# A change to a kernel

A Trainium2 kernel in raw Bass. Each change is traced through the code before it is run; then its result is given, and at the end why.

## The inputs

From the reference program:

~~~python
D_MODEL = 1024
BATCH = 1
SEQ = 1024
DEPTH = 2
N_MIXERS = 2
N_ATTN_LAYERS = (DEPTH + 1) // 2
N_POOL_LAYERS = DEPTH // 2
N_HEADS = 8
HEAD_DIM = D_MODEL // (2 * N_HEADS)
V_DIM = 2 * HEAD_DIM
QK_WIDTH = 2 * N_HEADS * HEAD_DIM
ROT_DIM = HEAD_DIM // 4
ROPE_THETA = 500000.0
Q_BLOCK = 128
SUBLN_EPS = 1e-5
POOL_WINDOWS = (2, 4, 8, 16)
N_POOL_GROUPS = len(POOL_WINDOWS)
POOL_GROUP_DIM = D_MODEL // N_POOL_GROUPS
N_GROUPS = 4
EXPERTS_PER_GROUP = 8
N_EXPERTS = N_GROUPS * EXPERTS_PER_GROUP
TOP_K = 2
D_EXPERT = D_MODEL // 2
MOE_BLOCK = 128
ROUTER_BIAS_SCALE = 0.01
DEEPNORM_ALPHA = (2 * DEPTH) ** 0.25
DEEPNORM_BETA = (8 * DEPTH) ** -0.25
LN_EPS = 1e-5
CHUNK = 64
EPS = 1e-6
ROPE_THETA_2 = 10000.0
RET_HEADS = 4
RET_HEAD_DIM = 64
RET_WIDTH = RET_HEADS * RET_HEAD_DIM
MLA_HEADS = 8
MLA_NOPE = 64
MLA_ROPE = 32
MLA_V = 64
MLA_WIDTH = MLA_HEADS * MLA_V
MLA_Q_RANK = 256
MLA_KV_RANK = 128
GLA_HEADS = 4
GLA_DK = 32
GLA_DV = 64
GLA_KWIDTH = GLA_HEADS * GLA_DK
def setup_inputs(seed=0):
    out = dict(first_inputs(seed))
    for name, value in second_inputs(seed + 1).items():
        if name != "x":
            out[name + "_2"] = value
    return out
def setup_inputs(seed=0):
    import zlib
    import numpy as np
    out = dict(_drawn_inputs(seed))
    spreads = {}
    factors = {'attn_lk1': 3.566,
     'attn_lq2': 4.2,
     'attn_sub_g': 4.379,
     'pool_scale': 6.112,
     'moe_b_grp_router': 6.973,
     'moe_b_exp_router': 5.045,
     'norm_w_2': 6.9,
     'ada_b_2': 2.87,
     'mla_q_norm_2': 8.0,
     'w_uq_2': 2.723,
     'mla_kv_norm_2': 8.0,
     'gla_b_g2_2': 8.0,
     'gla_norm_2': 8.0,
     'final_norm_2': 2.874}
    for name, (base, spread) in spreads.items():
        noise = np.random.default_rng([zlib.crc32(name.encode()), seed]).standard_normal(out[name].shape)
        drawn = base * np.exp(spread * noise) if base else spread * noise
        out[name] = jnp.asarray(drawn.astype(out[name].dtype))
    for name, factor in factors.items():
        out[name] = (out[name] * factor).astype(out[name].dtype)
    return out
~~~

## The kernel

This version passes the check below. Parts that the changes do not touch are left out, as marked.

~~~python
import math
from contextlib import ExitStack
import numpy as np
import concourse.bass as bass
from concourse import mybir
F32 = mybir.dt.float32
F32R = mybir.dt.float32r
I32 = mybir.dt.int32
ALU = mybir.AluOpType
ACT = mybir.ActivationFunctionType
AX = mybir.AxisListType
P = 128
SEQ = 1024
D = 1024
TILES = SEQ // P
KC = D // P
HALF = 512
HEADS = 8
HD = 64
VD = 2 * HD
QKV = 3 * D
# ... lines 22 to 31 left out
BLOCKS = EXPERTS + OVER
BCOLS = BLOCKS + 2
POOL_WINDOWS = (2, 4, 8, 16)
PG = D // len(POOL_WINDOWS)
RH, RD = 4, 64
# ... lines 37 to 48 left out
NCHUNK = 6
CW = IN_COLS // NCHUNK
def constant_parts():
# ... lines 52 to 69 left out
    scale = RD ** -0.5
# ... lines 71 to 81 left out
def inverse_counts():
    t = np.arange(SEQ)
    return np.stack([1.0 / np.minimum(t + 1, w) for w in POOL_WINDOWS]).astype(np.float32).reshape(1, -1)
class Phase:
# ... lines 86 to 91 left out
    def sb(self, name, shape, dt=F32):
        return self.stack.enter_context(self.nc.sbuf_tensor(f"{self.name}_{name}", shape, dt))
    def ps(self, name, shape):
        return self.stack.enter_context(self.nc.psum_tensor(f"{self.name}_{name}", shape, F32))
    def sem(self, name):
        s = self.nc.alloc_semaphore(f"{self.name}_{name}")
        self.sems.append(s)
        return s
# ... lines 100 to 104 left out
class Chain:
    def __init__(self, eng, sem, base=0):
        self.eng, self.sem, self.base, self.n = eng, sem, base, 0
    def __call__(self, ins):
        self.n += 1
        ins.then_inc(self.sem, 1)
        return ins
    def wait(self):
        self.eng.wait_ge(self.sem, self.base + self.n)
def rows(ap, i):
    return ap[i * P:(i + 1) * P, :] if isinstance(i, int) else ap[bass.ds(i * P, P), :]
# ... lines 116 to 118 left out
class Angles:
    def __init__(self, ph, K, positions, tabs):
        self.K, self.positions, self.tabs = K, positions, tabs
# ... lines 122 to 126 left out
        self.p_in, self.own, self.r_ready, self.t_ready, self.t_stored = (
            ph.sem(n) for n in ("p_in", "ang_own", "rest_ready", "tabs_ready", "tabs_stored"))
    def load(self, nc, sp):
        with nc.allow_non_contiguous_dma(reason="1024 positions"):
            sp.dma_start(self.pi[:, :], self.positions.rearrange("o (t p) -> p (o t)", p=P)).then_inc(self.p_in, 16)
# ... lines 132 to 136 left out
        ch = Chain(dve, self.own)
# ... lines 138 to 162 left out
    def store(self, sp):
        sp.wait_ge(self.t_ready, 1)
# ... lines 165 to 237 stand in the diff
    return dve.tensor_tensor(lo, src, hi.bitcast(F32), ALU.subtract)
def split_turn(t):
    return [2 * t - 2, 2 * t - 1] if 1 <= t <= TILES // 2 else []
class SplitRows:
    STAGES = 3
    def __init__(self, ph, src, gain=None):
        self.src, self.gain = src, gain
        self.raw = ph.sb("raw", [P, self.STAGES, D])
        self.hi, self.lo = ph.sb("w_hi", [P, KC, D], F32R), ph.sb("w_lo", [P, KC, D], F32R)
        self.raw_in = [ph.sem(f"raw_in{u}") for u in range(self.STAGES)]
        self.hi_ready, self.lo_ready = ph.sem("w_hi_ready"), ph.sem("w_lo_ready")
    def load(self, sp, k):
        n = self.STAGES
        if k >= n:
            sp.wait_ge(self.lo_ready, k - n + 1)
        sp.dma_start(self.raw[:, k % n, :], self.src[k * P:(k + 1) * P, :]).then_inc(self.raw_in[k % n], 16)
    def split_hi(self, act, k):
        n = self.STAGES
        act.wait_ge(self.raw_in[k % n], 16 * (k // n) + 16)
        if self.gain is not None:
            act.activation(self.hi[:, k, :], self.raw[:, k % n, :], ACT.Copy, scale=self.gain).then_inc(self.hi_ready, 1)
        else:
            part_hi(act, self.hi[:, k, :], self.raw[:, k % n, :]).then_inc(self.hi_ready, 1)
    def split_lo(self, dve, k):
        dve.wait_ge(self.hi_ready, k + 1)
        lo, raw, hi = self.lo[:, k, :], self.raw[:, k % self.STAGES, :], self.hi[:, k, :]
        if self.gain is not None:
            dve.scalar_tensor_tensor(lo, raw, self.gain, hi.bitcast(F32), ALU.mult, ALU.subtract).then_inc(self.lo_ready, 1)
        else:
            part_lo(dve, lo, raw, hi).then_inc(self.lo_ready, 1)
def split_product(nc, acc, a, b, start=True, stop=True):
    n = len(a[0])
    for k in range(n):
        nc.tensor.matmul(acc, a[0][k], b[0][k], start=(start and k == 0), stop=False)
        nc.tensor.matmul(acc, a[0][k], b[1][k], start=False, stop=False)
        last = nc.tensor.matmul(acc, a[1][k], b[0][k], start=False, stop=(stop and k == n - 1))
    return last
def phase_qkv(nc, K, x, w_qkv, qkv, y=None, positions=None, tabs=None):
    SLOTS = 4
    HH = HALF // HD
    with Phase(nc, "qkv") as ph:
# ... lines 279 to 286 left out
        acc = ph.ps("acc", [P, SLOTS, HALF])
# ... lines 288 to 300 left out
        def columns(s):
            return (NCHUNK - 1) * HALF if isinstance(s, int) and s == 0 else (s - 1) * HALF
        with nc.Block() as block:
            @block.sync
            def _(sp):
# ... lines 306 to 314 left out
                def store(s, t, done):
                    sp.wait_ge(*done)
                    settle(sp)
                    sp.dma_start(qkv[t * P:(t + 1) * P, bass.ds(columns(s), HALF)], row[:, t % SLOTS, :]).then_inc(stored[t % SLOTS], 16)
# ... lines 319 to 359 left out
            def _(pool):
                pool.memset(zero[:, :], 0.0).then_inc(zero_set, 1)
            @block.tensor
            def _(pe):
# ... lines 364 to 370 left out
                def chunk(s, u):
# ... lines 372 to 374 left out
                    for t in range(TILES):
# ... lines 376 to 380 left out
                        cols = slice(t * P, (t + 1) * P)
# ... lines 382 to 422 left out
            def _(dve):
# ... lines 424 to 432 left out
                def chunk(s, u):
                    rotated = not (isinstance(s, int) and s in (0, NCHUNK - 1))
                    for t in range(TILES):
# ... lines 436 to 455 left out
                        elif isinstance(s, int) and s == 0:
                            dve.sem_inc(row_done, 1)
# ... lines 458 to 462 left out
                for k in range(1, KC):
                    w_los(0, 0, k)
# ... lines 465 to 471 stand in the diff
    BIASES = maps + 1
    dq = maps * dk
    diff = maps == 2
# ... lines 475 to 481 left out
    with Phase(nc, name) as ph:
# ... lines 483 to 487 left out
        bias = ph.sb("bias", [P, 2, EXPS])
# ... lines 489 to 492 left out
        o_ps = ph.ps("o_ps", [P, 2, HALF // 2])
        (k_in, q_in, k_ready, k_copied, q_ready, q_copied, t_ready, t_copied, s_ready, bias_ready, exp_done, a_ready,
         o_ready, o_done, own, masks_ready) = (ph.sem(n) for n in (
            "k_in", "q_in", "k_ready", "k_copied", "q_ready", "q_copied", "t_ready", "t_copied", "s_ready", "bias_ready",
            "exp_done", "a_ready", "o_ready", "o_done", "own", "masks_ready"))
        v_in, stored = ([ph.sem(f"{n}{b}") for b in range(2)] for n in ("v_in", "stored"))
        if diff:
            lq = ph.sb("lq", [P, 4, HD])
            lt = ph.sb("lt", [P, 2, HD])
# ... lines 502 to 507 stand in the diff
        def prob_of(n, part, mp):
            return (wide, narrow)[part][:, n % 2, mp, 0:(tiles_of(n)[part] + 1) * P]
# ... lines 510 to 512 left out
        with nc.Block() as block:
            @block.sync
            def _(sp):
# ... lines 516 to 521 left out
                def store(h):
                    sp.wait_ge(o_done, PAIRS * h + PAIRS)
                    sp.dma_start(out(h), o_sb[:, h % 2, :, :]).then_inc(stored[h % 2], 16)
# ... lines 525 to 527 left out
                if diff:
                    for n, part in enumerate(lam_parts):
                        sp.dma_start(lq[:, n, :], part.partition_broadcast(P)).then_inc(l_in, 16)
                sp.wait_ge(k_ready, 2)
                load_k(1)
# ... lines 533 to 538 stand in the diff
                        load_k(h + 2)
                    if h > 0:
                        store(h - 1)
                        if h + 1 < HEADS:
                            load_v(h + 1)
# ... lines 544 to 549 stand in the diff
            @block.tensor
            def _(pe):
                def transposes(pieces, ready):
                    for n, piece in enumerate(pieces):
# ... lines 554 to 562 left out
                def scores(n):
# ... lines 564 to 568 left out
                    for part, i in enumerate(tiles_of(n)):
                        if before >= 0:
                            pe.wait_ge(exp_done, EXPS * before + maps * (part + 1))
                        cols = (i + 1) * P
# ... lines 573 to 608 left out
                for n in range(N):
# ... lines 610 to 621 left out
                    transposes(blocks(n, 0, range(4, TILES - i)), t_ready)
                    if i == 0:
# ... lines 624 to 629 stand in the diff
                    if ahead < HEADS:
# ... lines 631 to 633 left out
                    if ahead < HEADS:
# ... lines 635 to 638 left out
            def _(act):
                act.copy(identr[:, :], K["ident"]).then_inc(masks_ready, 1)
                act.copy(maskr[:, :], mask).then_inc(masks_ready, 1)
# ... lines 642 to 645 left out
                def copy_t(n, g, at, count):
                    act.wait_ge(t_ready, 3 * n + g + 1)
                    act.copy(aT[:, at:at + count, :], tp[:, 0:count, :]).then_inc(t_copied, 1)
                def exp(n, part, mp):
                    act.wait_ge(bias_ready, BIASES * n + (part * maps + 1 if part else mp + 1))
                    h, t = n // PAIRS, tiles_of(n)[part]
                    act.activation(prob_of(n, part, mp), scores_of(n, part, mp), ACT.Exp,
                                   bias=bias[:, n % 2, part * maps + mp:part * maps + mp + 1], scale=1.0,
                                   accum_out=totals[:, h, mp, t:t + 1]).then_inc(exp_done, 1)
                def evacuate(n):
                    act.wait_ge(o_ready, n + 1)
# ... lines 657 to 662 stand in the diff
                for part in range(2):
                    for mp in range(maps):
                        exp(0, part, mp)
                copy_k(0, 1)
# ... lines 667 to 672 stand in the diff
                    copy_t(n, 0, B0, 4)
# ... lines 674 to 681 left out
                    if what == "k" and h < HEADS:
                        copy_k(part, h)
                    copy_t(n, 2, SM, i + 1)
                    if ahead:
                        for mp in range(maps):
# ... lines 687 to 692 stand in the diff
                def copy_q(part, h):
                    dve.wait_ge(q_ready, 2 * h + part + 1)
                    dve.tensor_scalar(qT[:, h % 2, part * HALF:(part + 1) * HALF].rearrange("p (n c) -> p n c", n=4),
                                      tp[0:dq, :, :], scale, None, ALU.mult).then_inc(q_copied, 1)
                def maxima(n):
# ... lines 698 to 702 left out
                    if diff:
                        src = s_ps[:, 4 * HALF:].rearrange("p (m c) -> p m c", m=2)[:, :, 0:(tiles_of(n)[1] + 1) * P]
                    else:
                        src = scores_of(n, 1, 0)
                    dve.tensor_reduce(bias[:, n % 2, maps:2 * maps], src, AX.X, ALU.max, negate=True).then_inc(bias_ready, 1)
                def combine(n, part):
                    h, t = n // PAIRS, tiles_of(n)[part]
                    r = ratio[:, n % 2, part:part + 1]
                    dve.wait_ge(exp_done, EXPS * n + maps * (part + 1))
# ... lines 712 to 759 left out
def with_constants(nc, stack, consts, body):
    parts = constant_parts()
    width = sum(a.shape[1] for a in parts.values())
    held = stack.enter_context(nc.sbuf_tensor("constants", [P, width], F32))
    K, at = {}, 0
    for name, a in parts.items():
        K[name] = held[:, at:at + a.shape[1]]
        at += a.shape[1]
    SETTLED.append(nc.alloc_semaphore("settled"))
    with Phase(nc, "load") as ph:
        loaded = ph.sem("loaded")
        with nc.Block() as block:
            @block.sync
            def _(sp):
# ... lines 774 to 784 stand in the diff
    dve.wait_ge(rstd_ready, i + 2)
# ... lines 786 to 794 left out
def phase_out_norm(nc, K, name, mix, w_out, h_in, g, b, w_gr, b_gr, w_er, b_er, h_out, logits, weights=None,
                   totals=None, sub_g=None):
    NL = GROUPS + EXPERTS
    heads = totals is not None
    T = TILES
    with Phase(nc, name) as ph:
# ... lines 801 to 812 left out
        acc = ph.ps("acc", [P, 2, HALF])
        lg = ph.ps("lg", [P, 1, HALF])
        small_in, res_in, xp_ready, x_hi, x_lo, hp_ready, hT_ready, acc_ready, r_ready = (ph.sem(n) for n in (
            "small_in", "res_in", "xp_ready", "x_hi", "x_lo", "hp_ready", "hT_ready", "acc_ready", "r_ready"))
        ms_ready, rstd_ready, h_ready, lg_ready, lg_done, stored, own = (ph.sem(n) for n in (
# ... lines 818 to 1037 left out
            def _(pool):
                pool.memset(half[:, :], -0.5).then_inc(rstd_ready, 1)
                pool.wait_ge(rstd_ready, 1)
                def head_power(i):
                    if heads:
                        pool.wait_ge(hv_ready, i + 1)
                        if i > 0:
                            pool.wait_ge(x_ready, i)
                        pool.tensor_tensor(hr[:, :], hv[:, :], half[:, :], ALU.pow).then_inc(hr_ready, 1)
                head_power(0)
                head_power(1)
                for i in range(T):
                    if i + 2 < T:
                        head_power(i + 2)
                    pool.wait_ge(ms_ready, i + 1)
                    pool.tensor_tensor(rstd[:, :], mv[:, 1:2], half[:, 0:1], ALU.pow).then_inc(rstd_ready, 1)
def phase_route(nc, K, name, logits, gates, dest_i, tok_i, blk_i, pairs_i):
    T = TILES
    NL = GROUPS + EXPERTS
    with Phase(nc, name) as ph:
# ... lines 1058 to 1066 left out
        ones = ph.sb("ones", [P, P])
        cnt, nov, cum, ob, obe, zero = (t2(n, EXPERTS) for n in ("cnt", "nov", "cum", "ob", "obe", "zero"))
        d1, d2, s1, s2, b1, b2 = (t2(n) for n in ("d1", "d2", "s1", "s2", "b1", "b2"))
        A = ph.sb("A", [P, T, 2, P])
# ... lines 1071 to 1079 left out
        own, m_ready, ranked, exp_in, exp_out, ab_ready, tok_ready = (ph.sem(n) for n in (
            "own", "m_ready", "ranked", "exp_in", "exp_out", "ab_ready", "tok_ready"))
        with nc.Block() as block:
            @block.scalar
            def _(act):
                act.wait_ge(exp_in, 1)
                act.activation(ge[:, :, :], ge[:, :, :], ACT.Exp).then_inc(exp_out, 1)
                act.wait_ge(exp_in, 2)
                act.activation(ex[:, :], ex[:, :], ACT.Exp).then_inc(exp_out, 1)
            @block.tensor
            def _(pe):
                pe.wait_ge(m_ready, 1)
                nc.tensor.matmul(pr[:, :, :], K["before"], M[:, :, :], start=True, stop=False)
                nc.tensor.matmul(pr[:, :, :], ones[:, :], S[:, :, :], start=False, stop=True)
                nc.tensor.matmul(pc[:, :], ones[:, :], S8[:, :], start=True, stop=True).then_inc(ranked, 1)
                pe.wait_ge(ab_ready, 1)
                for t in range(T):
                    for c in range(2):
                        last = nc.tensor.matmul(pt[:, :], A[:, t, c, :], B[:, t, c, :], start=(t + c == 0),
                                                stop=(t == T - 1 and c == 1))
                last.then_inc(tok_ready, 1)
# ... lines 1101 to 1216 left out
        src = self.sources[n][e:e + 1, :, :] if isinstance(e, int) else self.sources[n][bass.ds(e, 1), :, :]
# ... lines 1218 to 1224 left out
def phase_experts(nc, K, name, h, weights, tok_i, blk_i, pairs_i, y):
# ... lines 1226 to 1228 left out
    with Phase(nc, name) as ph:
# ... lines 1230 to 1252 left out
        with nc.Block() as block:
# ... lines 1254 to 1272 left out
            def _(pool):
                n = early_pairs(pool)
                def gather(b, u):
                    pool.tensor_copy(idx[:, u, :], tok_i[:, bass.ds(b, 1)] if not isinstance(b, int) else tok_i[:, b:b + 1]).then_inc(idx_ready, 1)
                    pool.wait_ge(idx_ready, b + 1)
                    settle(pool)
                    pool.indirect_dma_start(out=xg[:, u, :], out_offset=None, in_=h,
                                            in_offset=bass.IndirectOffsetOnAxis(ap=idx[:, u, :], axis=0)).then_inc(x_in[u], 16)
                gather(0, 0)
                gather(1, 1)
                with pool.Fori(0, n) as p:
                    for u in range(2):
                        pool.wait_ge(tp_ready, 4 * p + (2 * u + 2))
                        gather(2 * p + (u + 2), u)
# ... lines 1287 to 1337 left out
            def _(act):
# ... lines 1339 to 1351 left out
                def silu(b):
                    act.wait_ge(g_ready, b + 1)
                    if not (isinstance(b, int) and b == 0):
                        act.wait_ge(h_ready, b)
                    act.activation(sg[:, :], gp[:, :], ACT.Silu).then_inc(silu_done, 1)
# ... lines 1357 to 1364 left out
                def store(b, u):
                    act.wait_ge(y_done, 2 * b + 4)
                    settle(act)
                    act.dma_start(y[bass.ds(b * P, P), :], ysb[:, u, :]).then_inc(stored[u], 16)
# ... lines 1369 to 1442 left out
def phase_combine(nc, K, name, h, y, gates, dest_i, g, b, out):
    with Phase(nc, name) as ph:
# ... lines 1445 to 1450 left out
        small_in, idx_ready, scaled, used, ms_ready, rstd_ready, h_ready, own, norm_own = (
            ph.sem(n) for n in ("small_in", "idx_ready", "scaled", "used", "ms_ready", "rstd_ready", "h_ready", "own", "norm_own"))
        h_in, y_in, stored = ([ph.sem(f"{n}{u}") for u in range(2)] for n in ("h_in", "y_in", "stored"))
        PAIRS = TILES // 2
        with nc.Block() as block:
            @block.sync
            def _(sp):
                def load(i, u):
                    sp.dma_start(hin[:, u, :], rows(h, i)).then_inc(h_in[u], 16)
                def store(i, u):
                    sp.wait_ge(h_ready, i + 1)
                    sp.dma_start(rows(out, i), hn[:, u, :]).then_inc(stored[u], 16)
                load(0, 0)
                load(1, 1)
                for n, row in enumerate((g, b)):
                    sp.dma_start(gb[:, n, :], row.partition_broadcast(P)).then_inc(small_in, 16)
                with sp.Fori(0, PAIRS - 1) as p:
                    for u in range(2):
                        i = 2 * p + u
                        sp.wait_ge(used, i + 1)
                        load(i + 2, u)
                        store(i, u)
                for u in range(2):
                    store(TILES - 2 + u, u)
                for u in range(2):
                    sp.wait_ge(stored[u], 16 * (PAIRS + 1))
# ... lines 1477 to 1502 left out
            def _(act):
                with act.Fori(0, PAIRS) as p:
                    for u in range(2):
                        i = 2 * p + u
                        act.wait_ge(h_in[u], 16 * p + 16)
                        act.activation(hin[:, u, :], hin[:, u, :], ACT.Copy, scale=ALPHA).then_inc(scaled, 1)
            @block.vector
            def _(dve):
                dve.wait_ge(small_in, 32)
                for u in range(2):
                    dve.sem_inc(stored[u], 16)
                def add(i, u, turn):
                    at = slice(i, i + 1) if isinstance(i, int) else bass.ds(i, 1)
                    ch = Chain(dve, own, 4 * i)
                    dve.wait_ge(scaled, i + 1)
                    dve.wait_ge(y_in[u], 32 * turn + 32)
                    if not (isinstance(i, int) and i < 2):
                        dve.wait_ge(h_ready, i - 1)
                    ch(dve.scalar_tensor_tensor(r[:, u, :], yin[:, u, 0, :], gates[:, 0, at], hin[:, u, :], ALU.mult, ALU.add))
                    ch.wait()
                    dve.scalar_tensor_tensor(r[:, u, :], yin[:, u, 1, :], gates[:, 1, at], r[:, u, :],
                                             ALU.mult, ALU.add).then_inc(used, 1)
                    dve.wait_ge(used, i + 1)
                    layer_norm_steps(dve, ch, r[:, u], stats[:, u], mv[:, u], ms_ready)
# ... lines 1527 to 1537 left out
                    add(2 * p + 2, 0, p + 1)
                    norm(2 * p + 1, 1, p)
# ... lines 1540 to 1546 stand in the diff
    CG = PG // P
    with Phase(nc, "pool") as ph:
        w = ph.sb("w", [P, KC, D])
        wg = ph.sb("wg", [P, NG, CG, PG])
        lsb = ph.sb("ls", [P, D])
        xin = ph.sb("x", [P, XB, D])
# ... lines 1553 to 1559 stand in the diff
        up = ph.ps("up", [P, 2, HALF])
        yp = ph.ps("yp", [P, 2, HALF])
        x_in = [ph.sem(f"x_in{u}") for u in range(XB)]
# ... lines 1563 to 1575 stand in the diff
                    if i >= XB:
                        sp.wait_ge(tp_ready, 2 * (i - XB) + 2)
                    sp.dma_start(xin[:, i % XB, :], rows(h, i)).then_inc(x_in[i % XB], 16)
                for k in range(KC):
                    sp.dma_start(w[:, k, :], w_in[k * P:(k + 1) * P, :]).then_inc(w_in_s, 16)
# ... lines 1581 to 1609 stand in the diff
                    pe.wait_ge(x_in[i % XB], 16 * (i // XB) + 16)
                    for b in range(2):
                        pe.wait_ge(tp_copied, 2 * i + b + 1)
                        for k in range(4):
# ... lines 1614 to 1620 stand in the diff
                        pe.wait_ge(u_copied, 2 * ct + c + 1)
                        for k in range(KC):
                            last = nc.tensor.matmul(up[:, c, :], w[:, k, ct * P:(ct + 1) * P], hT[:, k, c * HALF:(c + 1) * HALF],
                                                    start=(k == 0), stop=(k == KC - 1))
                        last.then_inc(u_ready, 1)
                def outputs(g):
                    pe.wait_ge(p_ready, CG * (g + 1))
                    for t in range(TILES):
                        if t % 2 == 0:
                            pe.wait_ge(y_done, TILES // 2 * g + t // 2 + 1)
                        for k in range(CG):
                            last = nc.tensor.matmul(yp[:, t // 2 % 2, t % 2 * PG:(t % 2 + 1) * PG], pT[:, k, t * P:(t + 1) * P],
                                                    wg[:, g, k, :], start=(k == 0), stop=(k == CG - 1))
                        if t % 2:
                            last.then_inc(y_ready, 1)
                channels(0)
                channels(1)
# ... lines 1638 to 1648 stand in the diff
            def _(act):
                act.sem_inc(tp_copied, 2)
                act.sem_inc(u_copied, 2)
                with act.Fori(0, TILES) as i:
# ... lines 1653 to 1659 stand in the diff
                        act.wait_ge(p_ready, ct)
                    for c in range(2):
                        act.wait_ge(u_ready, 2 * ct + c + 1)
                        act.copy(u[:, PADW + c * HALF:PADW + (c + 1) * HALF], up[:, c, :]).then_inc(u_copied, 1)
            @block.vector
            def _(dve):
                ch = Chain(dve, own)
                ch(dve.memset(s[:, :, 0:PADW], 0.0))
                dve.memset(u[:, 0:PADW], 0.0).then_inc(padded, 1)
                ch.wait()
                dve.wait_ge(padded, 1)
                dve.sem_inc(y_done, 2)
                def window(ct):
                    g = ct // CG
                    dve.wait_ge(u_copied, 2 * ct + 4)
                    src, step, n = u[:, :], 1, 0
                    while step < POOL_WINDOWS[g]:
# ... lines 1677 to 1687 stand in the diff
                        dve.wait_ge(stored, 16 * g)
                    for t in range(0, TILES, 2):
# ... lines 1690 to 1712 stand in the diff
    assert sum(b - a for a, b in PIECES) == IN_COLS and max(b - a for a, b in PIECES) <= HALF
    LATENT, ROTATED = 1, 2
    AB, SLOTS, LAG = 3, 4, 2
    NP = len(PIECES)
    LW = MQR + MKVR
    with Phase(nc, name) as ph:
# ... lines 1719 to 1721 left out
        mod_sb, tab_sb = ph.sb("mod", [P, 2, D]), ph.sb("tabs", [P, 2, TILES, RD // 2])
# ... lines 1723 to 1735 left out
        acc = ph.ps("acc", [P, AB, HALF])
        lt = ph.ps("lt", [P, 4, P])
        lp = ph.ps("lp", [P, 2, HALF])
        (raw_in, mod_in, tab_in, small_in, x_sq, x_pow, h_ready, tp_ready, h_hi, h_lo, w_hi, w_lo, acc_ready, acc_done,
         row_done, ms_ready, lr_ready, lat_ready, lt_ready, latT_ready, lp_ready, lp_copied, mla_done,
         own, pool_own) = (ph.sem(n) for n in (
# ... lines 1742 to 1793 left out
            def _(pool):
                ch = Chain(pool, pool_own)
                ch(pool.memset(half[:, :], -0.5))
                ch.wait()
                for i in range(TILES):
                    pool.wait_ge(x_sq, i + 1)
                    ch(pool.tensor_scalar(ms_x[:, i:i + 1], ss[:, i:i + 1], 1.0 / D, RMS_EPS, ALU.mult, ALU.add))
                    ch.wait()
                    pool.tensor_tensor(rstd[:, i:i + 1], ms_x[:, i:i + 1], half[:, 0:1], ALU.pow).then_inc(x_pow, 1)
                for i in range(TILES):
                    pool.wait_ge(ms_ready, i + 1)
                    pool.tensor_tensor(lr[:, :], ms[:, :], half[:, 0:2], ALU.pow).then_inc(lr_ready, 1)
# ... lines 1806 to 1995 left out
def phase_mix_out(nc, K, name, proj, mla_o, x, w_g2, b_g2, gla_norm, w_out, mod, final_norm, out):
    final = final_norm is not None
    with Phase(nc, name) as ph:
# ... lines 1999 to 2031 left out
        u0, u1, op, acc = (ph.ps(n, [P, HALF]) for n in ("u0", "u1", "op", "acc"))
# ... lines 2033 to 2040 left out
        with nc.Block() as block:
# ... lines 2042 to 2050 left out
                def store(i):
                    sp.wait_ge(S["xn_ready"], i + 1)
                    sp.dma_start(rows(out, i), xn[:, :]).then_inc(S["stored"], 16)
# ... lines 2054 to 2111 left out
            def _(pe):
                T, M = nc.tensor.transpose, nc.tensor.matmul
# ... lines 2114 to 2249 left out
            def _(dve):
# ... lines 2251 to 2273 left out
                def finish(i):
                    if final:
                        ch = Chain(dve, S["res_own"], n_res * i + 4)
                        dve.wait_ge(S["fr_ready"], i + 1)
                        ch(dve.scalar_tensor_tensor(xn[:, :], xn[:, :], fr[:, 0:1], fn[:, :], ALU.mult, ALU.mult))
                        ch.wait()
                        dve.sem_inc(S["xn_ready"], 1)
                def tile(i, finished=None):
                    ch = Chain(dve, S["own"], n_tile * i + 1)
# ... lines 2283 to 2369 left out
def program(nc, A, consts, out):
    def scratch(name, *shape):
        return nc.dram_tensor(f"scratch_{name}", shape, F32, kind="Internal").ap()
    qkv, mix, y = scratch("qkv", SEQ, QKV), scratch("mix", SEQ, D), scratch("y", BLOCKS * P, D)
    h = [scratch(f"h{n}", SEQ, D) for n in range(4)]
    proj, mla_o, x1 = scratch("proj", SEQ, IN_COLS), scratch("mla_o", SEQ, MH * MV), scratch("x1", SEQ, D)
    mods, tabs = scratch("mods", 2, 3, D), scratch("tabs", P, 2, TILES, RD // 2)
    mq, mk, mkv = scratch("mq", SEQ, MH * MQ), scratch("mk", SEQ, MH * MQ), scratch("mkv", SEQ, MH * (NOPE + MV))
    with ExitStack() as stack:
# ... lines 2379 to 2382 left out
        totals = held("totals", [P, HEADS, 2, TILES])
        tok_i, blk_i, pairs_i = held("tok_i", [P, BCOLS], I32), held("blk_i", [P, BCOLS], I32), held("pairs_i", [P, 1], I32)
        def moe_layer(K, l, mix_w, h_in, h_mid, h_out, totals=None, sub_g=None):
            r = slice(l, l + 1)
            with ExpertWeights(nc, f"weights{l}", A["moe_w_gate"][l], A["moe_w_up"][l], A["moe_w_down"][l]) as weights:
                phase_out_norm(nc, K, f"out{l}", mix, mix_w, h_in, A["ln_g"][l, 0:1, :], A["ln_b"][l, 0:1, :],
                               A["moe_w_grp_router"][l], A["moe_b_grp_router"][r, :], A["moe_w_exp_router"][l],
                               A["moe_b_exp_router"][r, :], h_mid, logits, weights, totals, sub_g)
                phase_route(nc, K, f"route{l}", logits, gates, dest_i, tok_i, blk_i, pairs_i)
                phase_experts(nc, K, f"experts{l}", h_mid, weights, tok_i, blk_i, pairs_i, y)
            phase_combine(nc, K, f"combine{l}", h_mid, y, gates, dest_i, A["ln_g"][l, 1:2, :], A["ln_b"][l, 1:2, :], h_out)
# ... lines 2394 to 2403 stand in the diff
                r = slice(l, l + 1)
                mod = mods[l]
                phase_project(nc, K, f"project{l}", src, A["w_in_2"][l], A["mla_q_norm_2"][r, :], A["w_uq_2"][l],
                              A["mla_kv_norm_2"][r, :], A["w_ukv_2"][l], mod, tabs, proj, mq, mk, mkv)
# ... lines 2408 to 2411 left out
                src = x1
# ... lines 2413 to 2418 left out
def kernel(**inputs):
# ... lines 2420 to 2423 left out
    for name in _INS:
        a = np.ascontiguousarray(inputs[name])
        arrays[f"in_{name}_dram"] = a
        args[name] = nc.dram_tensor(f"in_{name}_dram", a.shape, mybir.dt.from_np(a.dtype), kind="ExternalInput").ap()
# ... lines 2428 to 2431 left out
    args["inverse_counts"] = nc.dram_tensor("counts_dram", arrays["counts_dram"].shape, F32, kind="ExternalInput").ap()
# ... lines 2433 to 2436 left out
~~~

## The check

Each version is built for the chip and then run in the instruction-level simulator with its race detector on. The run must end, and the outputs must be finite and agree with the reference within bounds. A version can fail by a data race, a semaphore race, a deadlock, NaN or inf, wrong values, a read of memory that it has not written, or a refusal by the build. The simulator fills memory that was never written with NaN and refuses most reads of bytes that still belong to an earlier tile.

## Change 1, to the kernel above

~~~diff
--- before.py
+++ after.py
@@ -165,73 +165,69 @@
         sp.dma_start(self.tabs, self.t[:, :, :, :]).then_inc(self.t_stored, 16)
         sp.wait_ge(self.t_stored, 16)
 class Modulation:
+    STAGES = 4
+    MK = 3 * D // P
+    AHEAD = 2
+    TOTAL_AT = (14, 27)
     def __init__(self, ph, c, ada_w, ada_b, norm_w, mods):
         self.c, self.ada_w, self.ada_b, self.norm_w, self.mods = c, ada_w, ada_b, norm_w, mods
         self.cs = ph.sb("c", [P, KC])
-        self.w = ph.sb("ada", [P, 2, 3 * D])
-        self.acc = ph.sb("ada_sum", [P, 3 * D])
-        self.nw = ph.sb("nw", [1, D])
-        self.rows = ph.sb("mod_rows", [1, 3, D])
-        self.ones = ph.sb("ones", [P, P])
-        self.bank = ph.ps("mod", [P, 2, HALF])
-        self.w_in = [ph.sem(f"ada_in{u}") for u in range(2)]
-        self.c_in, self.b_in, self.nw_in, self.cleared, self.c_act, self.added, self.m_ready, self.m_done, self.m_stored = (
-            ph.sem(n) for n in ("c_in", "b_in", "nw_in", "cleared", "c_act", "ada_added", "mod_ready", "mod_done", "mod_stored"))
+        self.w = ph.sb("ada", [P, self.STAGES, 3 * D])
+        self.acc = ph.sb("ada_sum", [P, 2, 3 * D])
+        self.ones = ph.sb("ones", [P, 1])
+        self.bias, self.nw = ph.sb("ada_bias", [P, 2, self.MK]), ph.sb("nw", [P, 2, KC])
+        self.cols = ph.sb("mod_cols", [P, 2, self.MK])
+        self.w_in = [ph.sem(f"ada_in{u}") for u in range(self.STAGES)]
+        self.small_in, self.ones_set, self.c_act, self.added, self.m_ready, self.m_taken, self.m_done, self.m_stored, self.own = (
+            ph.sem(n) for n in ("ada_small", "ones_set", "c_act", "ada_added", "mod_ready", "mod_taken", "mod_done", "mod_stored", "mod_own"))
     def load_small(self, nc, sp):
-        with nc.allow_non_contiguous_dma(reason="one column of c"):
-            sp.dma_start(self.cs[:, :], self.c.rearrange("o (k p) -> p (o k)", p=P)).then_inc(self.c_in, 16)
-    def load_layer(self, sp, l):
-        sp.wait_ge(self.cleared, l + 2)
-        sp.dma_start(self.acc[0:1, :], self.ada_b[l:l + 1, :]).then_inc(self.b_in, 16)
-        if l > 0:
-            sp.wait_ge(self.m_done, NCHUNK * l)
-        sp.dma_start(self.nw[:, :], self.norm_w[l:l + 1, :]).then_inc(self.nw_in, 16)
+        with nc.allow_non_contiguous_dma(reason="vectors as columns"):
+            sp.dma_start(self.cs[:, :], self.c.rearrange("o (k p) -> p (o k)", p=P)).then_inc(self.small_in, 16)
+            for l in range(2):
+                sp.dma_start(self.bias[:, l, :], self.ada_b[l:l + 1, :].rearrange("o (k p) -> p (o k)", p=P)).then_inc(self.small_in, 16)
+                sp.dma_start(self.nw[:, l, :], self.norm_w[l:l + 1, :].rearrange("o (k p) -> p (o k)", p=P)).then_inc(self.small_in, 16)
     def load(self, sp, n):
-        if n >= 2:
-            sp.wait_ge(self.added, n - 1)
-        sp.dma_start(self.w[:, n % 2, :], rows(self.ada_w[n // KC], n % KC)).then_inc(self.w_in[n % 2], 16)
+        if n >= self.STAGES:
+            sp.wait_ge(self.added, n - self.STAGES + 1)
+        sp.dma_start(self.w[:, n % self.STAGES, :], rows(self.ada_w[n // KC], n % KC)).then_inc(self.w_in[n % self.STAGES], 16)
     def silu(self, act):
-        act.wait_ge(self.c_in, 16)
+        act.wait_ge(self.small_in, 16 * 5)
         act.activation(self.cs[:, :], self.cs[:, :], ACT.Silu).then_inc(self.c_act, 1)
-    def clear(self, pool, l):
-        if l == 0:
-            pool.memset(self.ones[:, :], 1.0).then_inc(self.cleared, 1)
+    def add(self, pool, n):
+        l, k = divmod(n, KC)
+        u = n % self.STAGES
+        acc, w, c = self.acc[:, l, :], self.w[:, u, :], self.cs[:, k:k + 1]
+        pool.wait_ge(self.w_in[u], 16 * (n // self.STAGES) + 16)
+        if k == 0:
+            pool.tensor_scalar(acc, w, c, None, ALU.mult).then_inc(self.added, 1)
         else:
-            pool.wait_ge(self.m_ready, NCHUNK * l)
-        pool.memset(self.acc[:, :], 0.0).then_inc(self.cleared, 1)
-    def add(self, dve, n):
-        l, k = divmod(n, KC)
-        if k == 0:
-            dve.wait_ge(self.b_in, 16 * l + 16)
-            dve.wait_ge(self.c_act, 1)
-        else:
-            dve.wait_ge(self.added, n)
-        dve.wait_ge(self.w_in[n % 2], 16 * (n // 2) + 16)
-        dve.scalar_tensor_tensor(self.acc[:, :], self.w[:, n % 2, :], self.cs[:, k:k + 1], self.acc[:, :],
-                                 ALU.mult, ALU.add).then_inc(self.added, 1)
-    def total(self, nc, pe, l):
+            pool.wait_ge(self.added, n)
+            pool.scalar_tensor_tensor(acc, w, c, acc, ALU.mult, ALU.add).then_inc(self.added, 1)
+    def total(self, nc, pe, l, bank):
+        pe.wait_ge(self.ones_set, 1)
         pe.wait_ge(self.added, KC * l + KC)
-        for n in range(NCHUNK):
-            at = NCHUNK * l + n
-            if at >= 2:
-                pe.wait_ge(self.m_done, at - 1)
-            nc.tensor.matmul(self.bank[:, n % 2, :], self.ones[:, :], self.acc[:, n * HALF:(n + 1) * HALF],
-                             start=True, stop=True).then_inc(self.m_ready, 1)
-    def put(self, dve, l):
-        dve.wait_ge(self.nw_in, 16 * l + 16)
-        if l > 0:
-            dve.wait_ge(self.m_stored, 16 * l)
-        for n in range(NCHUNK):
-            part, s = n // 2, slice(n % 2 * HALF, (n % 2 + 1) * HALF)
-            dve.wait_ge(self.m_ready, NCHUNK * l + n + 1)
-            src = self.bank[0:1, n % 2, :]
-            if part == 1:
-                dve.scalar_tensor_tensor(self.rows[:, 0, s], src, 1.0, self.nw[:, s], ALU.add, ALU.mult).then_inc(self.m_done, 1)
-            else:
-                dve.tensor_copy(self.rows[:, 1 if part == 0 else 2, s], src).then_inc(self.m_done, 1)
-    def store(self, sp, l):
-        sp.wait_ge(self.m_done, NCHUNK * l + NCHUNK)
-        sp.dma_start(self.mods[l].rearrange("(o a) n -> o a n", o=1), self.rows[:, :, :]).then_inc(self.m_stored, 16)
+        for k in range(self.MK):
+            last = nc.tensor.matmul(bank[:, k:k + 1], self.acc[:, l, k * P:(k + 1) * P], self.ones[:, :], start=True, stop=True)
+        last.then_inc(self.m_ready, 1)
+    def take(self, act, l, bank):
+        act.wait_ge(self.m_ready, l + 1)
+        act.copy(self.cols[:, l, :], bank[:, 0:self.MK]).then_inc(self.m_taken, 1)
+    def finish(self, pool, l):
+        ch = Chain(pool, self.own, 2 * l)
+        cols = self.cols[:, l, :]
+        pool.wait_ge(self.m_taken, l + 1)
+        ch(pool.tensor_tensor(cols, cols, self.bias[:, l, :], ALU.add))
+        ch.wait()
+        scale = cols[:, KC:2 * KC]
+        ch(pool.tensor_scalar(scale, scale, 1.0, None, ALU.add))
+        ch.wait()
+        pool.tensor_tensor(scale, scale, self.nw[:, l, :], ALU.mult).then_inc(self.m_done, 1)
+    def store(self, nc, sp, l):
+        sp.wait_ge(self.m_done, l + 1)
+        with nc.allow_non_contiguous_dma(reason="columns back to rows"):
+            for r, part in enumerate((1, 0, 2)):
+                sp.dma_start(self.mods[l, r:r + 1, :].rearrange("o (k p) -> p (o k)", p=P),
+                             self.cols[:, l, part * KC:(part + 1) * KC]).then_inc(self.m_stored, 16)
 def part_hi(act, hi, src):
     return act.copy(hi, src)
 def part_lo(dve, lo, src, hi):
@@ -465,7 +461,7 @@
                 each_chunk(dve, chunk)
                 if angles:
                     angles.reduce(dve)
-def phase_attention(nc, K, name, q, k, v, out, maps, dk, dv, mask, scale, totals, lam_parts=None):
+def phase_attention(nc, K, name, q, k, v, out, maps, dk, dv, mask, scale, totals, lam_parts=None, modulation=None):
     PAIRS = TILES // 2
     N = HEADS * PAIRS
     EXPS = 2 * maps
@@ -502,6 +498,7 @@
             ls = ph.sb("ls", [P, 4])
             nlam = ph.sb("nlam", [P, 1])
             l_in, l_sum, l_exp = (ph.sem(n) for n in ("l_in", "l_sum", "l_exp"))
+        m = Modulation(ph, *modulation) if modulation is not None else None
         def scores_of(n, part, mp):
             at = (mp * 2 + (4 - mp) * part if diff else n % 2 * 3 + 2 * part) * HALF
             return s_ps[:, at:at + (tiles_of(n)[part] + 1) * P]
@@ -533,6 +530,10 @@
                 sp.wait_ge(q_ready, 2)
                 load_q(1)
                 load_v(1)
+                if m:
+                    m.load_small(nc, sp)
+                    for n in range(m.STAGES):
+                        m.load(sp, n)
                 for h in range(HEADS):
                     if h + 2 < HEADS:
                         sp.wait_ge(k_ready, 2 * h + 4)
@@ -544,6 +545,14 @@
                     if h + 2 < HEADS:
                         sp.wait_ge(q_ready, 2 * h + 4)
                         load_q(h + 2)
+                    if m:
+                        for n in range(m.STAGES + m.AHEAD * h, min(m.STAGES + m.AHEAD * (h + 1), 2 * KC)):
+                            m.load(sp, n)
+                        if h == 4:
+                            m.store(nc, sp, 0)
+                        if h == HEADS - 1:
+                            m.store(nc, sp, 1)
+                            sp.wait_ge(m.m_stored, 16 * 6)
                 store(HEADS - 1)
                 for b in range(2):
                     sp.wait_ge(stored[b], 16 * HEADS // 2)
@@ -624,6 +633,8 @@
                         pe.wait_ge(v_in[h % 2], 16 * (h // 2) + 16)
                     if n > 0:
                         pe.wait_ge(o_done, n)
+                    if m and n in m.TOTAL_AT:
+                        m.total(nc, pe, m.TOTAL_AT.index(n), o_ps[:, 0, dv:])
                     outputs(n, 0, range(4), B0)
                     pe.wait_ge(t_copied, 3 * n + 2)
                     what, part, ahead = turned(n)
@@ -657,6 +668,8 @@
                     h = n // PAIRS
                     if n % PAIRS == 0 and h >= 2:
                         act.wait_ge(stored[h % 2], 16 * (h // 2))
+                    if m and n in m.TOTAL_AT:
+                        m.take(act, m.TOTAL_AT.index(n), o_ps[:, 0, dv:])
                     act.copy(pair(o_sb[:, h % 2, :, :], n), o_ps[:, :, 0:dv]).then_inc(o_done, 1)
                 copy_k(0, 0)
                 copy_k(1, 0)
@@ -667,6 +680,8 @@
                 if diff:
                     act.wait_ge(l_sum, 1)
                     act.activation(ls[:, 2:4], ls[:, 0:2], ACT.Exp).then_inc(l_exp, 1)
+                if m:
+                    m.silu(act)
                 for n in range(N):
                     i = n % PAIRS
                     ahead = n + 1 < N
@@ -687,6 +702,16 @@
                             exp(n + 1, 1, mp)
                 if diff:
                     evacuate(N - 1)
+            @block.gpsimd
+            def _(pool):
+                if m:
+                    pool.memset(m.ones[:, :], 1.0).then_inc(m.ones_set, 1)
+                    pool.wait_ge(m.c_act, 1)
+                    for l in range(2):
+                        for k in range(KC):
+                            m.add(pool, KC * l + k)
+                    for l in range(2):
+                        m.finish(pool, l)
             @block.vector
             def _(dve):
                 ch = Chain(dve, own)
@@ -774,11 +799,11 @@
                 sp.dma_start(held[:, :], consts).then_inc(loaded, 16)
                 sp.wait_ge(loaded, 16)
     body(K)
-def diff_attention(nc, K, qkv, lam_parts, mix, totals):
+def diff_attention(nc, K, qkv, lam_parts, mix, totals, modulation):
     def heads(base, width, ap=None):
         return lambda h: (ap if ap is not None else qkv)[:, h * width + base:h * width + base + width].rearrange("(t p) c -> p t c", p=P)
     phase_attention(nc, K, "diff", heads(0, VD), heads(D, VD), heads(2 * D, VD), heads(0, VD, mix), 2, HD, VD,
-                    K["causal"], HD ** -0.5, totals, lam_parts)
+                    K["causal"], HD ** -0.5, totals, lam_parts, modulation)
 def affine(dve, ch, r, mv, gb, rstd, rstd_ready, i, out, h_ready):
     ch(dve.scalar_tensor_tensor(out[:, :], r[:, :], mv[:, 0:1], gb[:, 0, :], ALU.subtract, ALU.mult))
     ch.wait()
@@ -1540,7 +1565,7 @@
                 add(TILES - 1, 1, PAIRS - 1)
                 norm(TILES - 2, 0, PAIRS - 1)
                 norm(TILES - 1, 1, PAIRS - 1)
-def phase_pool(nc, K, h, w_in, w_grp, ls, counts, mix, modulation):
+def phase_pool(nc, K, h, w_in, w_grp, ls, counts, mix):
     PADW = 16
     XB = 4
     NG = len(POOL_WINDOWS)
@@ -1553,7 +1578,7 @@
         hT = ph.sb("hT", [P, KC, SEQ])
         u = ph.sb("u", [P, PADW + SEQ])
         s = ph.sb("s", [P, 2, PADW + SEQ])
-        inv_count = ph.sb("inv_count", [P, NG, SEQ])
+        inv_count, edge = ph.sb("inv_count", [P, NG, PADW]), ph.sb("edge", [P, PADW])
         pT = ph.sb("pT", [P, CG, SEQ])
         ysb = ph.sb("y", [P, TILES, PG])
         tp = ph.ps("tp", [P, 2, 4, P])
@@ -1563,13 +1588,7 @@
         w_in_s, small_in, tp_ready, tp_copied, u_ready, u_copied, p_ready, y_ready, y_done, stored, own, padded = (
             ph.sem(n) for n in ("w_in", "small_in", "tp_ready", "tp_copied", "u_ready", "u_copied", "p_ready",
                                 "y_ready", "y_done", "stored", "own", "padded"))
-        m = Modulation(ph, *modulation)
-        ADDS = (2, 2, 2, 2, 3, 3, 2, 0)
         with nc.Block() as block:
-            @block.gpsimd
-            def _(pool):
-                for l in range(2):
-                    m.clear(pool, l)
             @block.sync
             def _(sp):
                 for i in range(TILES):
@@ -1581,29 +1600,14 @@
                 for g in range(NG):
                     sp.dma_start(wg[:, g, :, :], w_grp[g].rearrange("(k p) n -> p k n", p=P)).then_inc(small_in, 16)
                 sp.dma_start(lsb[:, :], ls.partition_broadcast(P)).then_inc(small_in, 16)
-                sp.dma_start(inv_count[:, :, :], counts.partition_broadcast(P)).then_inc(small_in, 16)
+                for g in range(NG):
+                    sp.dma_start(inv_count[:, g, :], counts[:, g * SEQ:g * SEQ + PADW].partition_broadcast(P)).then_inc(small_in, 16)
                 def store(g):
                     sp.wait_ge(y_done, 2 + TILES // 2 * (g + 1))
                     sp.dma_start(mix[:, g * PG:(g + 1) * PG].rearrange("(t p) c -> p t c", p=P), ysb[:, :, :]).then_inc(stored, 16)
-                m.load_small(nc, sp)
-                m.load_layer(sp, 0)
-                at = 0
-                for ct in range(KC):
-                    if ct == 4:
-                        m.load_layer(sp, 1)
-                    for n in range(at, at + ADDS[ct]):
-                        m.load(sp, n)
-                    at += ADDS[ct]
-                    if ct == 3:
-                        store(0)
-                    if ct == 5:
-                        store(1)
-                m.store(sp, 0)
-                store(2)
-                m.store(sp, 1)
-                store(3)
+                for g in range(NG):
+                    store(g)
                 sp.wait_ge(stored, 16 * NG)
-                sp.wait_ge(m.m_stored, 32)
             @block.tensor
             def _(pe):
                 for i in range(TILES):
@@ -1614,7 +1618,7 @@
                             last = nc.tensor.transpose(tp[:, b, k, :], xin[:, i % XB, (4 * b + k) * P:(4 * b + k + 1) * P], K["ident"])
                         last.then_inc(tp_ready, 1)
                 pe.wait_ge(w_in_s, 16 * KC)
-                pe.wait_ge(small_in, 16 * (NG + 2))
+                pe.wait_ge(small_in, 16 * (2 * NG + 1))
                 pe.wait_ge(tp_copied, 2 + 2 * TILES)
                 def channels(ct):
                     for c in range(2):
@@ -1638,11 +1642,7 @@
                 for g in range(NG):
                     if g + 1 < NG:
                         channels(CG * (g + 1))
-                    if g == NG - 1:
-                        m.total(nc, pe, 1)
                     outputs(g)
-                    if g == 1:
-                        m.total(nc, pe, 0)
                     if g + 1 < NG:
                         channels(CG * (g + 1) + 1)
             @block.scalar
@@ -1653,7 +1653,6 @@
                     for b in range(2):
                         act.wait_ge(tp_ready, 2 * i + b + 1)
                         act.activation(hT[:, 4 * b:4 * b + 4, bass.ds(i * P, P)], tp[:, b, :, :], ACT.Copy).then_inc(tp_copied, 1)
-                m.silu(act)
                 act.wait_ge(padded, 1)
                 for ct in range(KC):
                     if ct > 0:
@@ -1677,11 +1676,13 @@
                         ch(dve.tensor_tensor(s[:, n % 2, PADW:], src[:, PADW:], src[:, PADW - step:PADW + SEQ - step], ALU.add))
                         ch.wait()
                         src, step, n = s[:, n % 2, :], 2 * step, n + 1
-                    ch(dve.tensor_tensor(s[:, n % 2, PADW:], src[:, PADW:], inv_count[:, g, :], ALU.mult))
-                    ch.wait()
+                    ch(dve.tensor_tensor(edge[:, :], src[:, PADW:2 * PADW], inv_count[:, g, :], ALU.mult))
                     if ct % CG == 0 and g > 0:
                         dve.wait_ge(y_ready, TILES // 2 * g)
-                    dve.tensor_tensor(pT[:, ct % CG, :], s[:, n % 2, PADW:], u[:, PADW:], ALU.subtract).then_inc(p_ready, 1)
+                    ch(dve.scalar_tensor_tensor(pT[:, ct % CG, PADW:], src[:, 2 * PADW:], 1.0 / POOL_WINDOWS[g], u[:, 2 * PADW:],
+                                                ALU.mult, ALU.subtract))
+                    ch.wait()
+                    dve.tensor_tensor(pT[:, ct % CG, 0:PADW], edge[:, :], u[:, PADW:2 * PADW], ALU.subtract).then_inc(p_ready, 1)
                     dve.wait_ge(p_ready, ct + 1)
                 def outputs(g):
                     if g > 0:
@@ -1690,23 +1691,14 @@
                         dve.wait_ge(y_ready, TILES // 2 * g + t // 2 + 1)
                         dve.tensor_tensor(ysb[:, t:t + 2, :], yp[:, t // 2 % 2, :].rearrange("p (a c) -> p a c", a=2),
                                           lsb[:, g * PG:(g + 1) * PG].unsqueeze(1).to_broadcast([P, 2, PG]), ALU.mult).then_inc(y_done, 1)
-                def adds(ct):
-                    for n in range(sum(ADDS[:ct]), sum(ADDS[:ct + 1])):
-                        m.add(dve, n)
-                dve.wait_ge(small_in, 16 * (NG + 2))
+                dve.wait_ge(small_in, 16 * (2 * NG + 1))
                 for ct in range(CG):
                     window(ct)
-                    adds(ct)
                 for g in range(NG):
-                    if g == NG - 1:
-                        m.put(dve, 1)
                     outputs(g)
-                    if g == 1:
-                        m.put(dve, 0)
                     if g + 1 < NG:
                         for ct in range(CG * (g + 1), CG * (g + 2)):
                             window(ct)
-                            adds(ct)
 def phase_project(nc, K, name, x, w_in, q_norm, w_uq, kv_norm, w_ukv, mod, tabs, proj, mq, mk, mkv):
     PIECES = [(COLS["mz"][0], COLS["mz"][1]), (COLS["mq"][0], COLS["mkr"][1]), (COLS["rq"][0], COLS["rk"][1]),
               (COLS["rv"][0], COLS["rz"][1]), (COLS["gq"][0], COLS["gv"][1]), (COLS["gg"][0], COLS["gz"][1])]
@@ -2394,10 +2386,10 @@
         def body(K):
             x = A["x"][0]
             phase_qkv(nc, K, x, A["attn_w_qkv"][0], qkv, y, A["positions_2"], tabs)
-            diff_attention(nc, K, qkv, [A[f"attn_{n}"] for n in ("lq1", "lk1", "lq2", "lk2")], mix, totals)
+            diff_attention(nc, K, qkv, [A[f"attn_{n}"] for n in ("lq1", "lk1", "lq2", "lk2")], mix, totals,
+                           (A["c_2"], A["ada_w_2"], A["ada_b_2"], A["norm_w_2"], mods))
             moe_layer(K, 0, A["attn_w_o"][0], x, h[0], h[1], totals, A["attn_sub_g"])
-            phase_pool(nc, K, h[1], A["pool_w_in"][0], A["pool_w_grp"][0], A["pool_scale"], A["inverse_counts"], mix,
-                       (A["c_2"], A["ada_w_2"], A["ada_b_2"], A["norm_w_2"], mods))
+            phase_pool(nc, K, h[1], A["pool_w_in"][0], A["pool_w_grp"][0], A["pool_scale"], A["inverse_counts"], mix)
             moe_layer(K, 1, A["pool_w_out"][0], h[1], h[2], h[3])
             src = h[3]
             for l in range(2):
~~~

### Trace

1. Hunks in order.
- `Modulation` is rewritten: `w` [P,4,3072], `acc` [P,2,3072], `ones` [P,1], `bias`, `nw` and `cols` as columns. Semaphores are `w_in[0..3]`, `small_in`, `ones_set`, `c_act`, `added`, `m_ready`, `m_taken`, `m_done`, `m_stored`, `own`. The adds and `finish` run on the Pool engine.
- `phase_attention` gains `modulation` and creates `m`.
- Sync: `load_small` and loads 0..3 come before the head loop. Inside it are two loads per head, `m.store(...,0)` at `h == 4`, and `m.store(...,1)` plus a wait at h = 7.
- Tensor: `m.total` at n = 14 and 27 into `o_ps[:, 0, dv:]`.
- Scalar: `m.take` in `evacuate`, and `m.silu` before the n loop.
- A new gpsimd block holds all adds, then both finishes.
- `diff_attention` and `body` pass the arguments on.
- `phase_pool` loses the modulation; `inv_count` shrinks to 16 columns per group, `edge` is new, `small_in` counts change, and `window` is split at column 16.

2. Small loads. `load_small` issues one DMA for c and two for each of two layers, five in all, each adding 16. `silu` waits `16 * 5` = 80, the full count of everything on that semaphore, so no partial mix can satisfy it. `silu` increments `c_act`; Pool waits for 1 before reading `cs`. `bias` and `nw` are read in `finish`, after `c_act`, hence after the same 80. Closed.

3. Slots of `w`. Load n uses slot n % 4 and for n >= 4 waits `added >= n - 3`. Load 4 waits 1, so add 0 has finished reading slot 0. Load 15 waits 12, so add 11 is done with slot 3. Add n waits `w_in[n%4]` at 16*(n//4)+16: add 0 at 16, add 7 at 32, add 15 at 64. Each slot has its own semaphore, and its next load waits for the earlier add. No race in the slots.

4. Accumulator. For k = 0 `tensor_scalar` writes all of `acc[:, l]`, so no clear is needed. Later adds wait `added >= n` before reading `acc`, which covers the Pool-to-Pool read. All operands are in SBUF, which the engine may access. `ones` is set before `ones_set`, which `total` waits for.

5. PSUM. `o_ps` is [P,2,256] fp32, 2 KiB, one bank. With dv = 128, `o_ps[:, 0, dv:]` is columns 128..255 of part 0, and 24 of them are used. Does a start flag in `total` damage the attention sums? `total` precedes `outputs(n, 0, ...)` on the same engine and follows `pe.wait_ge(o_done, n)`, so no group is open. The later start flag of the outputs clears bits over the bank, not data, as the Trainium skill's PSUM page says, and the 24 columns keep their values. Can the take read the bank while the outputs write it? `evacuate` first waits `o_ready >= n + 1`, and the take precedes the copy that raises `o_done`; the skill gives ScalarE a strict FIFO queue. The next matmul into the bank waits on that copy. Closed.

6. Arithmetic of `total`. Column k receives the sum over p of `acc[p, l, k*128 + m]` at partition m, which is element k*128+m of the row. `bias` and `nw` use the same `(k p) -> p (o k)` order. `finish` adds the bias, adds 1 to columns 8..15 and multiplies by the norm weight; `store` writes parts 1, 0, 2 to rows 0, 1, 2, the old order. Chain counts are 2 per layer, with base 2*l. Values agree.

7. Progress of Sync against Pool. Loads at head h are `range(4 + 2*h, min(6 + 2*h, 16))`. By hand: h = 0 gives 4, 5; h = 1 gives 6, 7; h = 3 gives 10, 11; h = 4 gives 12, 13; h = 5 gives 14, 15; h = 6 and 7 give none. In trip h = 4, right after loads 12 and 13, comes `m.store(nc, sp, 0)`, whose first line is `sp.wait_ge(self.m_done, l + 1)`, thus `m_done >= 1`.

Who increments `m_done`? Only the last line of `finish`. The gpsimd block runs `for l in range(2): for k in range(KC): m.add(pool, KC * l + k)`, all sixteen adds, and then a separate loop for `finish(0)` and `finish(1)`. So `finish(0)` stands behind adds 14 and 15 on Pool.

Add 14 waits `w_in[2] >= 16 * 3 + 16` = 64. That slot is filled by loads 2, 6, 10 and 14, so without load 14 the semaphore stops at 48. Load 14 is issued by Sync in trip h = 5, behind the wait for `m_done`. Does another queue issue it? `m.load` is called only in the Sync block, before the head loop and in it, so no.

The cycle is: Sync at h = 4 waits for `finish(0)`; `finish(0)` waits for add 14; add 14 waits for load 14; load 14 waits for Sync to leave h = 4. No timing changes this.

8. Is that trip reached? Its earlier waits are `k_ready >= 12`, `store(3)` with `o_done >= 16`, and `q_ready >= 12`, all from work up to head 4. Loads 12 and 13 need `added` of 9 and 10, which loads 8 and 9 from h = 2 supply. `total(0)` at n = 14 needs `added >= 8`, with loads through 7 issued in h = 1. Nothing there blocks sooner. Afterwards PE stops as well, at the latest at n = 27, where `total` waits `added >= 16` while Pool can reach only 14.

9. Pool phase. `small_in` gets 4 + 1 + 4 = 9 increments of 16, and both waits are `2 * NG + 1` = 9. `edge` covers the first 16 positions, as many as the largest window; beyond them the count equals the window, so `1.0 / POOL_WINDOWS[g]` is right. `pT[16:]` and `src[32:]` both hold 1008 columns. `ch.wait()` covers `edge` before it is read, and `p_ready` follows the chained write. The removed `m.put`, `m.total` and adds leave no wait without its increment there.

10. Space. `w` takes 48 KiB and `acc` 24 KiB per partition, plus under 1 KiB of small tiles. The attention phase's other tiles are in lines left out, so no total can be formed; nothing printed points to an overflow.

11. Ranking. Step 7 is certain on every schedule: the order on Sync and the order on Pool contradict each other. The other accesses close. The run is expected to stop with Sync waiting for `m_done`, Pool for `w_in[2]`, and the remaining engines behind them.

Verdict before the run: it deadlocks (chance of passing: 3 in 100).

### Result

The version was refused by the build.

~~~text
ValueError: I-4297: Engine Pool is invalid for TensorScalarPtr instruction. Must be DVE. A scalar_tensor_tensor runs only on the Vector engine (DVE), and the compiler refuses the program. Use nc.vector.scalar_tensor_tensor
  line 805, in diff_attention: phase_attention(nc, K, "diff", heads(0, VD), heads(D, VD), heads(2 * D, VD), heads(0, VD, mix), 2, HD, VD,
  line 705, in phase_attention: @block.gpsimd
  line 712, in _: m.add(pool, KC * l + k)
  line 205, in add: pool.scalar_tensor_tensor(acc, w, c, acc, ALU.mult, ALU.add).then_inc(self.added, 1)
~~~

## Trying a fix

The message refuses `pool.scalar_tensor_tensor(acc, w, c, acc, ...)` in `add`: the build accepts that operation only on the Vector engine. Change 1 moved the adds to Pool. The refusal comes at n = 1, the first add with `k` above 0; n = 0 had already passed its `tensor_scalar`, which takes a column `c` too. Step 4 checked memory access but not the opcode. A repair must form the product and the sum in two Pool instructions with a completion wait between them. Scaling the slot in place needs no new tile, because the reload waits for `added`. The extra increments of `own` move the base in `finish`. Step 7's cycle is still behind the refusal, so `finish(l)` goes directly after its layer's adds. No other printed Pool line uses the refused operation.

~~~diff
--- before.py
+++ after.py
@@ -203,5 +203,8 @@
         else:
             pool.wait_ge(self.added, n)
-            pool.scalar_tensor_tensor(acc, w, c, acc, ALU.mult, ALU.add).then_inc(self.added, 1)
+            ch = Chain(pool, self.own, (KC + 1) * l + k - 1)
+            ch(pool.tensor_scalar(w, w, c, None, ALU.mult))
+            ch.wait()
+            pool.tensor_tensor(acc, acc, w, ALU.add).then_inc(self.added, 1)
     def total(self, nc, pe, l, bank):
         pe.wait_ge(self.ones_set, 1)
@@ -214,5 +217,5 @@
         act.copy(self.cols[:, l, :], bank[:, 0:self.MK]).then_inc(self.m_taken, 1)
     def finish(self, pool, l):
-        ch = Chain(pool, self.own, 2 * l)
+        ch = Chain(pool, self.own, (KC + 1) * l + KC - 1)
         cols = self.cols[:, l, :]
         pool.wait_ge(self.m_taken, l + 1)
@@ -711,5 +714,4 @@
                         for k in range(KC):
                             m.add(pool, KC * l + k)
-                    for l in range(2):
                         m.finish(pool, l)
             @block.vector
~~~

Both Pool operations have accepted forms. `own` counts 7 for the adds and 2 for `finish`, so the bases are 0, 7, 9 and 16. `finish(0)` needs only the take at n = 14, which needs adds 0 to 7 and loads through h = 1. Sync passes `o_done >= 16` before load 12, so adds 8 and 9 can follow. Layer 1 closes at n = 27. The remaining risks are a later build check and the left-out lines. Chance of passing: 85 in 100.

The patched version passed the check.

The run confirms the two-instruction add and the earlier `finish(l)` together, in the simulator and not on a chip. Neither part ran alone, so step 7's cycle was not shown by a run. The patch cures the fault and keeps the adds on Pool. It gives up the fused multiply-add and any add of layer 1 before the take at n = 14. Both stores at `h == HEADS - 1` could also break the cycle. Two Pool instructions were not the only possible repair, as the try has it: the message itself names the Vector engine, at the price of taking the adds off Pool.

## Why change 1 failed

The rule comes from the builder's text: Pool has no `scalar_tensor_tensor`, whatever memory its operands lie in. Before the change, `Modulation.add` was given `dve` by the Vector block of `phase_pool`, so the same multiply-add stood on the one engine that takes it. The change moved that operation to Pool for every `k` above 0. A separate product and sum on Pool, with a wait between them, compute the same row.

On a chip. The build refuses this version, so no program exists and nothing reaches a chip.

On a chip. The build refuses this version, so no program exists and nothing reaches a chip.

The trace in hindsight. Step 4 left out the deciding check. It says "All operands are in SBUF, which the engine may access", which tests the memory but not whether Pool has the instruction. It names `tensor_scalar` and passes over the `scalar_tensor_tensor` beside it. The removed `dve.scalar_tensor_tensor` and the added `pool.scalar_tensor_tensor` showed the move of engine. The printed Pool blocks of the old kernel use `memset`, `tensor_scalar`, `tensor_tensor` and `tensor_copy`, never this one.

Step 11 ranked the deadlock first, although a build refusal precedes any run, so the stop that it expected and the verdict were wrong about this version. The cycle in step 7 recounts correctly from the printed lines, but no run reached it. The patched version does not have it: `finish(0)` comes directly after add 7 and needs no load beyond load 7, so `m_done` can reach 1 for the store at h = 4.

To carry over. When a change moves an instruction from the Vector engine to Pool, check that Pool accepts that instruction, apart from whether it can reach the operands; the build refuses `scalar_tensor_tensor` there.
